# A change to a kernel

A Trainium2 kernel in raw Bass. Each change is traced through the code before it is run; then its result is given, and at the end why.

## The inputs

From the reference program:

~~~python
D_MODEL = 1024
BATCH = 1
SEQ = 128
DEPTH = 2
DEC_BATCH = 1
DEC_SEQ = 512
PAST_LEN = 128
GRID_W = 64
ROPE_BASE = 10000.0
NORM_EPS = 1e-6
NEG_INF = -1e30
QBLOCK = 128
N_BRANCH = 4
BRANCH_W = 256
RET_H = 4
RET_DK = 64
RET_DV = 64
RET_CHUNK = 128
WIN_HQ = 4
WIN_HKV = 2
WIN_HD = 64
WINDOW = 128
WIN_BLOCK = 128
DIFF_H = 4
DIFF_D = 32
DIFF_DV = 2 * DIFF_D
MLA_H = 4
MLA_NOPE = 64
MLA_ROPE = 32
MLA_V = 64
MLA_QRANK = 256
MLA_KVRANK = 128
D_FF = 2816
CONV_W = 3
IN_SPLITS = (RET_H * RET_DK, RET_H * RET_DK, RET_H * RET_DV, RET_H * RET_DV, WIN_HQ * WIN_HD, WIN_HKV * WIN_HD, WIN_HKV * WIN_HD, DIFF_H * 2 * DIFF_D, DIFF_H * 2 * DIFF_D, DIFF_H * DIFF_DV, MLA_QRANK, MLA_KVRANK, MLA_ROPE)
IN_WIDTH = sum(IN_SPLITS)
kernel_name = 'hybrid_diffusion_step'
~~~

The reference program's inputs, by name, type and shape:

~~~text
x_prompt: float32 [1, 128, 1024]
x_sample: float32 [1, 512, 1024]
state_ret: float32 [1, 2, 2, 4, 64, 64]
cache_win_k: float32 [1, 2, 128, 2, 64]
cache_win_v: float32 [1, 2, 128, 2, 64]
cache_diff_k: float32 [1, 2, 128, 4, 64]
cache_diff_v: float32 [1, 2, 128, 4, 64]
cache_mla_ckv: float32 [1, 2, 128, 128]
cache_mla_krope: float32 [1, 2, 128, 32]
c: float32 [1, 1024]
c_ctx: float32 [1024]
w_mod: float32 [2, 1024, 6144]
b_mod: float32 [2, 6144]
g_mix: float32 [2, 1024]
w_in: float32 [2, 1024, 2720]
ret_decay: float32 [2, 2, 4]
win_sink: float32 [2, 4]
diff_lambda: float32 [2, 4, 32]
g_diff: float32 [2, 64]
g_mla_q: float32 [2, 256]
w_mla_uq: float32 [2, 256, 384]
g_mla_kv: float32 [2, 128]
w_mla_ukv: float32 [2, 128, 512]
w_branch: float32 [2, 4, 256, 1024]
w_gate: float32 [2, 1024, 4096]
b_gate: float32 [2, 4096]
w_out: float32 [2, 1024, 1024]
g_ffn: float32 [2, 1024]
w_up: float32 [2, 1024, 5632]
b_up: float32 [2, 5632]
w_conv: float32 [2, 3, 5632]
b_conv: float32 [2, 5632]
w_down: float32 [2, 2816, 1024]
g_final: float32 [1024]
~~~

## The kernel

This version passes the check below. Parts that the changes do not touch are left out, as marked.

~~~python
import math
from contextlib import ExitStack
import numpy as np
import concourse.bass as bass
from concourse import mybir
F32 = mybir.dt.float32
F32R = mybir.dt.float32r
ACT = mybir.ActivationFunctionType
ALU = mybir.AluOpType
AX = mybir.AxisListType
P = 128
D = 1024
KD = D // P
# ... lines 14 to 17 left out
T = TOK // P
NL = LAT // P
HALF = TOK // 2
PAST = 128
KEYS = TOK + PAST
# ... lines 23 to 26 left out
FFT = D_FF // P
BW = 256
# ... lines 29 to 31 left out
BANK = 512
PADDED = TOK + 2
# ... lines 34 to 55 left out
    at, where = 0, {}
# ... lines 57 to 88 left out
MOD_ORDER = [i for p in range(4) for i in (p, p + 4)] + list(range(8, 24))
PAIR_AT = {(g, dh, kh): 4 * g + 2 * dh + kh for g in range(2) for dh in range(2) for kh in range(2)}
def weight_units(li):
    mod = iter(MOD_ORDER[8 if li else 0:])
# ... lines 93 to 103 left out
    for kind, i in MLP:
        units.append((kind, i, True, li))
        if kind == "down" and i in PAIR_AT and li + 1 < DEPTH:
            units.append(("mod", MOD_ORDER[PAIR_AT[i]], False, li + 1))
    return units
ROW_BANK = ((0, 1, 2, 3, 4), (0, 1, 5, 6, 7))
TURN_BANK = {"in": ((2, 3), (1, 4), (3, 5), (6, 7), (4, 5)), "ffn": ((2, 3), (0, 1), (4, 5), (2, 3), (6, 7))}
SWEEPS = ((0, (0, 1, 2)), (1, (0, 1, 2)), (0, (3, 4)), (1, (3, 4)))
TURN_BASE = {(0, "in"): 0, (0, "ffn"): KD, (1, "in"): KD + T, (1, "ffn"): KD + 2 * T}
# ... lines 113 to 115 left out
WHOLE = ((0, 0, CTX), (1, CTX, TOK))
LAYER_UNITS = [weight_units(li) for li in range(DEPTH)]
UNITS = [unit for layer in LAYER_UNITS for unit in layer]
# ... lines 119 to 124 stand in the diff
LOW_BY_VECTOR = [("in", (0, 0)), ("in", (0, 1))]
def part_slots():
    slots, n = [], 0
    for key in SPLIT_KEYS:
        if key == ("up", 0):
            slots.append(WS)
        else:
            slots.append(n % WS)
# ... lines 133 to 136 left out
def part_slot(li, s):
    return WS if SLOT[s] == WS else (SLOT[s] + li * FLIP) % WS
def split_at(li, s):
    return UNIT_AT[(li,) + SPLIT_KEYS[s]]
# ... lines 141 to 147 stand in the diff
for a, (br, t, h) in enumerate(HEADS):
    MAPS += [(a, c) for c in range(2 if br == 2 else 1)]
FIRST_MAP = [next(m for m, (b, _) in enumerate(MAPS) if b == a) for a in range(len(HEADS))]
N_MAPS, N_HEADS = len(MAPS), len(HEADS)
EARLY = 10
def fill_order(br):
    n, at = br - 1, (8, 14, 18)[br - 1]
    gate = lambda c: ("gate", 16 * n + c)
    branch = lambda c: ("branch", 16 * n + c)
    mod, row = (lambda k: ("mod", at + k)), (lambda k: ("mod_row", at + k))
    if br == 1:
        return [[gate(10)], [branch(0), gate(11)], [branch(1)], [branch(2), mod(0)], [row(0), branch(3)], [gate(12)],
                [branch(4), mod(1)], [branch(5), row(1)], [branch(6), mod(2)], [branch(7), row(2)], [branch(8), gate(13)], [branch(9), mod(3)],
                [row(3)], [branch(10)], [branch(11), mod(4)], [branch(12), row(4)], [], [branch(13), mod(5)], [row(5)], [],
# ... lines 162 to 184 left out
    return next(i for i, step in enumerate(FILL[br]) if ("gate", 16 * (br - 1) + 4 * mp + 3) in step)
# ... lines 186 to 200 left out
def build(nc, a, outs):
    (y_prompt, y_sample, o_state, o_win_k, o_win_v, o_diff_k, o_diff_v, o_ckv, o_krope) = outs
    where, n_const = const_at()
    ctx = ExitStack()
    with ctx:
        slab = nc.alloc_sbuf_tensor("slab", [P, (nc.sbuf_usable_end - 1344) // 4], F32)
        top = [1536]
        def at(name, shape, dtype=F32, offset=None):
            size = int(np.prod(shape[1:])) * 4
            if offset is None:
                offset = top[0]
                top[0] += (size + 31) // 32 * 32
            assert offset + size <= nc.sbuf_usable_end - 64, (name, offset + size)
            return nc.alloc_sbuf_tensor_at(name, shape, dtype, offset=offset)
# ... lines 215 to 218 left out
        raw = [at(f"raw{i}", [P, 2048]) for i in range(RAW)]
        w_hi = [at(f"w_hi{i}", [P, 2048], F32R) for i in range(WS)]
        w_lo = [at(f"w_lo{i}", [P, 2048], F32R) for i in range(WS)]
        const = at("const", [P, n_const])
        ones = at("ones", [P, P])
        vcol = at("vcol", [P, 317])
        mcol = at("mcol", [P, 64])
        cond = at("cond", [P, 16])
        cond_c = at("cond_c", [P, KD, 34])
        mod = at("mod", [P, 48, 2])
# ... lines 229 to 244 left out
        st5 = at("st5", [P, 4, 20])
        stat = at("stat", [P, 7, 8])
        eps_c = at("eps_c", [P, 1])
        token = at("token", [P, 1])
        BASE = (top[0] + 31) // 32 * 32
# ... lines 250 to 285 left out
        w_br = at("w_br", [P, 2, D], offset=OTR + 5120)
# ... lines 287 to 291 left out
        mix_hi = at("mix_hi", [P, KD, TOK], F32R, offset=BASE)
        mix_lo = at("mix_lo", [P, KD, TOK], F32R, offset=BASE + 20480)
# ... lines 294 to 299 stand in the diff
        gate_rows = nc.dram_tensor("gate_rows", [DEPTH, 2, 2, D], F32).ap()
        t1 = at("t1", [P, 2, TOK], offset=NT + 5120)
        xn0 = at("xn0", [P, T, D], offset=BASE + 20480)
        xn = at("xn", [P, 2, D], offset=BASE + 57344)
        hn = at("hn", [P, 2, D], offset=BASE + 65536)
        part_out = at("part_out", [P, 2, BANK], offset=BASE + 73728)
        part_down = at("part_down", [P, 2, BANK], offset=BASE + 51392)
        grow = at("grow", [P, 2, D], offset=BASE + 77984)
        mod_turned = at("mod_turned", [P, 4, 32], offset=BASE + 86208)
        gate_row = at("gate_row", [P, BANK], offset=BASE + 85504)
        a_hi = at("a_hi", [P, ACT_SLOTS, PADDED], F32R, offset=BASE)
        a_lo = at("a_lo", [P, ACT_SLOTS, PADDED], F32R, offset=BASE + 25696)
        FB = BASE + 57344
        u_pad = at("u_pad", [P, 2, 2, UB], offset=FB)
        conv = at("conv", [P, 2, PADDED], offset=FB + 10304)
        usig = at("usig", [P, PADDED], offset=FB + 15456)
        act = at("act", [P, PADDED], offset=FB + 18048)
        y_tm = at("y_tm", [P, T, D], offset=BASE + 57344)
        g_fin = at("g_fin", [P, D], offset=H_HI)
        crow = at("crow", [16, P], offset=BASE + 49152)
        def c(name, lo=0, hi=None):
            s, n = where[name]
            return const[:, s + lo:s + (n if hi is None else hi)]
        ident = c("ident")
        ps = ctx.enter_context(nc.psum_tensor("ps", [P, 8 * BANK], F32))
# ... lines 325 to 328 left out
        def mod_col(i):
            return FILL_BANK[("mod", i)] * BANK
# ... lines 331 to 343 left out
            return ap.rearrange("p (a n) -> p a n", a=2)
        BMOD, GMIX, GFFN, BGATE, BUP, BCONV, GDIFF, WCONV = 0, 48, 56, 64, 96, 140, 184, (185, 229, 273)
# ... lines 346 to 357 stand in the diff
        ahead_done = Signal("modulation_ahead", 4)
        mvec_t, mvec_done = Signal("mod_vectors_transposed"), Signal("mod_vectors_ready")
        mod_done, scl_done = Signal("mod_ready", 20), Signal("scale_ready", 5)
        squared, rms_done, rstd_done, xn_done = Signal("row_squares"), Signal("row_rms"), Signal("row_rstd"), Signal("row_normed")
# ... lines 362 to 457 left out
        TAIL = 6 * BANK + 256
# ... lines 459 to 509 left out
        def raw_released(u):
            kind, i, split, li = UNITS[u]
            if split:
                return low_ready(li, SPLIT_KEYS.index((kind, i)))
            if kind == "mod":
                return [(mod_mm, counts(li)(mod_mm, MOD_ORDER.index(i) + 1))]
            return [(mla_mm, counts(li)(mla_mm, {"uq": 5 + T, "ukv": 7 + T + 4 + T + 1}[kind]))]
# ... lines 517 to 545 left out
        def _(sp):
            def load_small(li):
                one = slice(li, li + 1)
                loads = [0]
                def load(dst, src):
                    loads[0] += 1
                    sp.dma_start(dst, src).then_inc(small.sem, 16)
# ... lines 553 to 560 left out
                load(cache[:, 768:896], a["cache_mla_ckv"][0, one].rearrange("l p d -> p (l d)"))
                load(cache[:, 896:928], a["cache_mla_krope"][0, one].rearrange("l p d -> p (l d)"))
                for r in range(2):
# ... lines 564 to 595 stand in the diff
                sp.wait_ge(y_done.sem, t + 1)
                dst = y_prompt.rearrange("b p d -> p b d") if t == 0 else y_sample[:, (t - 1) * P:t * P, :].rearrange("b p d -> p b d")
                sp.dma_start(dst, y_tm[:, t:t + 1, :]).then_inc(y_out.sem, 16)
            sp.wait_ge(y_out.sem, 16 * T)
        @block.gpsimd
        def _(pool):
            for li in range(DEPTH):
                now = counts(li)
                for s in range(2 if li == 0 else 0, N_SPLIT):
                    u = split_at(li, s)
                    n = unit_cols(u) // 2 if s == 0 else unit_cols(u)
# ... lines 607 to 613 stand in the diff
            mm, tr = nc.tensor.matmul, nc.tensor.transpose
            pe.wait_ge(const_in.sem, 48)
            tr(bank(7, 0, 16), crow[:, :], ident[0:16, 0:16]).then_inc(cond_t.sem, 1)
            def turn_vectors(b):
# ... lines 618 to 634 stand in the diff
                        pe.wait_ge(sig.sem, count)
                    _, k, n = unit_shape[split_at(layer, s)]
                    return [w[part_slot(layer, s)][:, 0:k * n].rearrange("p (k n) -> p k n", k=k) for w in (w_hi, w_lo)]
                def product3(outs2, w_hl, w_at, x_hl, x_at, first, final):
                    for q, (wi, xi) in enumerate(((0, 0), (0, 1), (1, 0))):
                        for out, at_ in zip(outs2, x_at):
                            ins = mm(out, w_at(w_hl[wi]), at_(x_hl[xi]), start=first and q == 0, stop=final and q == 2)
                    return ins
                def mod_unit(i):
                    w = raw_unit("mod", i)
# ... lines 645 to 664 left out
                def mod_ahead(n, g):
                    if n % 4 < 2:
                        pe.wait_ge(up_done.sem, now(up_done, min(FFT, sum(UP_GROUPS[g]) + AHEAD)))
                    else:
                        pe.wait_ge(down_read.sem, now(down_read, 2 * T * g + T))
                    if n % 2:
                        sig, count = ahead_read(li + 1, n - 1)
                        pe.wait_ge(sig.sem, count)
                    mod_rows(li + 1, MOD_ORDER[n], ahead_col(n))
                def mod_transpose(i):
                    pe.wait_ge(row_done.sem, now(row_done, i - 7))
                    pe.wait_ge(mod_done.sem, now(mod_done, i - 4))
                    for m in range(2):
                        c0 = mod_t_col(i) + 2 * m
# ... lines 679 to 690 stand in the diff
                    pe.wait_ge(xn_done.sem, ROW_BASE[layer, which] + t + 1)
                    if t >= 2:
                        pe.wait_ge(t1_done.sem, TURN_BASE[layer, which] + t - 1)
                        pe.wait_ge(t1_act.sem, ROW_BASE[layer, which] - T + t - 1)
                    if which == "in" and t == 3:
                        pe.wait_ge(x_down.sem, counts(layer - 1)(x_down, n_down))
                    if which == "ffn" and t == 4:
                        pe.wait_ge(x_out.sem, counts(layer)(x_out, 2 * T))
                    for k in range(KD):
# ... lines 700 to 795 left out
                def attention(br):
                    head0 = 4 * T * (br - 1)
                    for i in range(STEPS):
# ... lines 799 to 809 left out
                        if i < 4 * T and br == 2:
                            a_ = head0 + i
                            _, t, h = HEADS[a_]
# ... lines 813 to 820 left out
                        if i < 4 * T and br == 3:
                            a_ = head0 + i
                            _, t, h = HEADS[a_]
# ... lines 824 to 828 left out
                        if LAG + 1 <= i <= 4 * T + LAG and (i - LAG) % 2 == 0:
                            a_ = head0 + i - LAG - 2
                            _, t, h = HEADS[a_]
# ... lines 832 to 854 left out
                                last = tr(at_, prob(m)[:, j * P:(j + 1) * P], ident)
                            last.then_inc(pt_mm.sem, 1)
                        for item in filling(br, i)[1:]:
# ... lines 858 to 863 stand in the diff
                        turn_channels(k + 2)
                        if k in (0, 1, 3):
                            mod_pair((1, 2, None, 3)[k])
                    behind = {(k, 4): lambda k=k: behind_channel(k) for k in range(KD - 2)}
                    in_product(0, behind=behind)
                else:
                    def turn_rest():
                        pe.wait_ge(t1_done.sem, TURN_BASE[li, "in"] + 4)
                        turn_vectors(7)
# ... lines 873 to 878 stand in the diff
                    pe.wait_ge(z_done.sem, now(z_done, t + 1))
                    if t >= 2:
# ... lines 881 to 1133 left out
                def down_sweep(g, dh, kh, tiles, ks=None):
# ... lines 1135 to 1139 left out
                    for t in tiles:
# ... lines 1141 to 1145 left out
                        if kh == 0 and dh == 1 and t >= 3 and (g, 0, 1) in PAIR_AT and li + 1 < DEPTH:
                            sig, count = ahead_read(li + 1, PAIR_AT[g, 0, 1])
# ... lines 1148 to 1164 left out
                def turn_mod_vectors():
                    pe.wait_ge(rows_in.sem, counts(li + 1)(rows_in, 16 * N_ROWS))
                    tr(bank(7, 0, 64), rows[0:64, 0, :], ident[0:64, 0:64]).then_inc(mvec_t.sem, 1)
                def down_tiles(g, dh, kh):
# ... lines 1169 to 1177 left out
                    if (g, dh, kh) in PAIR_AT and li + 1 < DEPTH:
                        if (g, dh, kh) == (0, 0, 0):
                            pe.wait_ge(up_done.sem, now(up_done, sum(UP_GROUPS[g]) + AHEAD))
# ... lines 1181 to 1191 left out
        def _(sc):
            act_ = nc.scalar.activation
            load_rows(sc, 0)
            sc.wait_ge(cond_raw.sem, 1)
# ... lines 1196 to 1208 stand in the diff
                nxt = [0]
                def round_unit():
                    s = nxt[0]
# ... lines 1212 to 1235 stand in the diff
                def take_row(i):
                    sc.wait_ge(mod_mm.sem, now(mod_mm, i + 1))
                    if i > 9:
                        sc.wait_ge(mod_t.sem, now(mod_t, i - 9))
                    act_(mod_row[:, i % 2, :], ps[:, mod_col(i):mod_col(i) + 256], ACT.Copy).then_inc(row_done.sem, 1)
                def row_rms(which, t, junk):
# ... lines 1242 to 1250 left out
                    act_(junk, x[:, t, :], ACT.Square, accum_out=st5[:, 2, t:t + 1]).then_inc(squared.sem, 1)
                    sc.wait_ge(squared.sem, n)
                    act_(st5[:, 0, t:t + 1], st5[:, 2, t:t + 1], ACT.Sqrt, bias=eps_c[:], scale=1.0 / D).then_inc(rms_done.sem, 1)
                def row_scaled(which, t):
                    sc.wait_ge(rstd_done.sem, ROW_BASE[li, which] + t + 1)
                    act_(xn[:, t % 2, :], x[:, t, :], ACT.Identity, scale=st5[:, 1, t:t + 1]).then_inc(xn_done.sem, 1)
                def root_table():
                    act_(stat[:, 6, 0:1], eps_c[:], ACT.Sqrt)
                def row_modulated(which, t):
                    sc.wait_ge(turn_mm.sem, TURN_BASE[li, which] + t + 1)
                    i, w = (0, 1)[which == "ffn"], min(t, 1)
                    for k in range(KD // 2):
                        src = bank(TURN_BANK[which][t][k // 4], k % 4 * P, k % 4 * P + P)
                        ins = act_(hn[:, t % 2, k * P:(k + 1) * P], src, ACT.Identity, scale=scl[:, i, k, w:w + 1], bias=mod[:, 24 * i + k, w:w + 1])
# ... lines 1265 to 1328 left out
                def take_gate(q):
# ... lines 1330 to 1333 left out
                    dst = gs[:, q % 4, :] if n else acc[:, m, half * HALF:(half + 1) * HALF]
                    act_(dst, bank(FILL_BANK[("gate", q)], 0, HALF), ACT.Tanh, bias=vcol[:, BGATE + 8 * n + m:BGATE + 8 * n + m + 1], scale=0.5)\
                        .then_inc(g_out.sem, 1)
                def attention(br):
                    head0 = 4 * T * (br - 1)
                    for i in range(STEPS):
                        if i >= LAG + 4 and (i - LAG) % 4 == 0:
                            take_heads(br, (i - LAG) // 4 - 1)
                        if i < 4 * T:
                            a_ = head0 + i
                            _, t, h = HEADS[a_]
                            nk = P * len(key_blocks(br, t))
                            for m2 in range(2 if br == 2 else 1):
# ... lines 1347 to 1350 left out
                                bias = stat[:, 1, m % 8:m % 8 + 1]
                                if br == 1:
                                    act_(stat[:, 3, m % 8:m % 8 + 1], sink[:, h:h + 1], ACT.Exp, bias=bias)
                                act_(prob(m)[:, 0:nk], bank(score_bank(m), 0, nk), ACT.Exp, bias=bias, scale=SCALES[br],
                                     accum_out=stat[:, 2, m % 8:m % 8 + 1]).then_inc(exp_done.sem, 1)
                        if LAG <= i < 4 * T + LAG:
# ... lines 1357 to 1367 left out
                            ins = act_(turned(a_).rearrange("p b q -> p (b q)")[:, 0:min(nk, BANK)], bank(pt_bank(br, a_), 0, min(nk, BANK)), ACT.Copy)
                            if nk > BANK:
                                ins = act_(turned(a_)[:, 4, :], ps[:, TAIL:TAIL + P], ACT.Copy)
                            ins.then_inc(pt_done.sem, 1)
# ... lines 1372 to 1383 left out
                act_(dec_t[:, 1, :], dec_t[:, 0, :], ACT.Exp, scale=-1.0)
                act_(dsum[:, 2:4], dsum[:, 0:2], ACT.Exp).then_inc(tab_exp.sem, 1)
                if li:
                    round_unit()
# ... lines 1388 to 1393 stand in the diff
                        act_(decay_f[:, 2 * odd + j, :], c("dpos"), ACT.Exp, scale=lgam[:, h:h + 1])
                        act_(decay_b[:, 2 * odd + j, :], c("dneg"), ACT.Exp, scale=lgam[:, 4 + h:5 + h])
                for r in range(2):
                    for j in range(2):
                        act_(qdec[:, 2 * r + j, :], c("rowb" if r else "rowf"), ACT.Exp, scale=lgam[:, 8 + 2 * r + j:9 + 2 * r + j])
                    act_(kdec[:, r, :], lgam[:, 4 * r:4 * r + 4], ACT.Exp, scale=c("colb" if r else "colf"))
                act_(cdec[:], lgam[:, 8:12], ACT.Exp, scale=float(P)).then_inc(tab_exp.sem, 1)
# ... lines 1401 to 1418 left out
                for t in range(T):
# ... lines 1420 to 1423 left out
                    src = bank(4 + t % 2, 0, BW).rearrange("p (k n) -> p k n", k=2)
# ... lines 1425 to 1436 left out
                for r in range(3):
                    sc.wait_ge(qk_mm.sem, now(qk_mm, r + 1))
                    if r == 2:
                        for half_ in range(2):
                            for g in range(2):
                                ins = act_(wk_t[64 * half_:64 * half_ + 64, g, :], ps[64 * g:64 * g + 64, 2 * BANK:2 * BANK + KEYS], ACT.Copy)
# ... lines 1443 to 1555 left out
                for kind, j in MLP:
                    if kind == "up":
# ... lines 1558 to 1561 left out
                        for part in range(2):
                            bias = vcol[:, BUP + FFT * part + j:BUP + FFT * part + j + 1]
                            u = u_pad[:, j % 2, part, :]
                            edge, b0, b1 = (CUT, s4 + part, s4 + part + 2) if j < 2 else (HALF, s4 + 2 * part, s4 + 2 * part + 1)
                            for d0, b, c0, n in ((1, b0, 0, CTX), (2 + CTX, b0, CTX, edge - CTX), (2 + edge, b1, 0, TOK - edge)):
                                ins = act_(u[:, d0:d0 + n], bank(b, c0, c0 + n), ACT.Identity, bias=bias)
# ... lines 1568 to 1570 left out
                    if kind == "up":
# ... lines 1572 to 1579 left out
                        act_(a_hi[:, j % ACT_SLOTS, :], act[:], ACT.Copy).then_inc(ah_done.sem, 1)
# ... lines 1581 to 1587 left out
        def _(ve):
            V = nc.vector
            tt, ts, stt = V.tensor_tensor, V.tensor_scalar, V.scalar_tensor_tensor
            V.memset(ones[:], 1.0).then_inc(made.sem, 1)
            V.memset(eps_c[:], EPS).then_inc(made.sem, 1)
            V.memset(lam_init[:], LAM0).then_inc(made.sem, 1)
            V.memset(cond_c[:], 0.0).then_inc(made.sem, 1)
            ve.wait_ge(made.sem, 4)
            ve.wait_ge(cond_t.sem, 1)
            V.tensor_copy(cond[:], bank(7, 0, 16)).then_inc(cond_raw.sem, 1)
            ve.wait_ge(cond_sig.sem, 1)
            ve.wait_ge(cond_raw.sem, 1)
            tt(cond[:], cond[:], stat[:, 0:2, :].rearrange("p a b -> p (a b)"), ALU.mult).then_inc(cond_done.sem, 1)
            ve.wait_ge(cond_done.sem, 1)
            cond_k = cond[:].rearrange("p (w k) -> p k w", w=2)
            V.tensor_copy(cond_c[:, :, 2:4], cond_k).then_inc(cond_done.sem, 1)
            step = Steps()
            def take_vectors(li):
                ve.wait_ge(vec_t.sem, counts(li)(vec_t, 1))
                V.tensor_copy(vcol[:], bank(7 if li else 6, 0, 317)).then_inc(vec_done.sem, 1)
# ... lines 1608 to 1623 stand in the diff
                    ve.wait_ge(mod_t.sem, now(mod_t, i - 7))
                    c0 = mod_t_col(i)
                    tt(mod[:, 2 * i:2 * i + 2, :], ps[:, c0:c0 + 4].rearrange("p (m w) -> p m w", m=2),
                       vcol[:, BMOD + 2 * i:BMOD + 2 * i + 2].unsqueeze(2).to_broadcast([P, 2, 2]), ALU.add).then_inc(mod_done.sem, 1)
                def take_ahead(n):
                    ve.wait_ge(mvec_done.sem, li + 2)
                    ve.wait_ge(mod_mm.sem, counts(li + 1)(mod_mm, n + 1))
                    c0, i, half = ahead_col(n), MOD_ORDER[n], slice(2 * (n % 2), 2 * (n % 2) + 2)
                    V.transpose(mod_turned[:, half, :].rearrange("p b r -> p (b r)"), ps[:, c0:c0 + 64]).then_inc(vstep.sem, 1)
                    ve.wait_ge(vstep.sem, step())
                    sig, count = ahead_read(li + 1, n)
                    tt(mod[:, 2 * i:2 * i + 2, :], mod_turned[:, half, 0:2],
                       mcol[:, 2 * i:2 * i + 2].unsqueeze(2).to_broadcast([P, 2, 2]), ALU.add).then_inc(sig.sem, 1)
                    if n % 2:
                        ve.wait_ge(ahead_done.sem, n // 2 + 1)
                        ve.wait_ge(sig.sem, count)
                        scale(0, 2 * (n // 2), 2)
                def take_pair(p):
                    ve.wait_ge(mvec_done.sem, 1)
                    ve.wait_ge(mod_mm.sem, now(mod_mm, 2 * p + 2))
                    c0 = pair_col(p)
                    V.transpose(mod_turned[:].rearrange("p b r -> p (b r)"), ps[:, c0:c0 + P]).then_inc(vstep.sem, 1)
                    ve.wait_ge(vstep.sem, step())
                    for second in range(2):
                        i = p + 4 * second
                        ins = tt(mod[:, 2 * i:2 * i + 2, :], mod_turned[:, 2 * second:2 * second + 2, 0:2],
                                 mcol[:, 2 * i:2 * i + 2].unsqueeze(2).to_broadcast([P, 2, 2]), ALU.add)
                    ins.then_inc(mod_done.sem, 1)
                    ve.wait_ge(mod_done.sem, now(mod_done, p + 1))
                    scale(0, 2 * p, 2)
                def scale(i, k0, n):
# ... lines 1655 to 1657 left out
                def channel_modulated(k):
                    ve.wait_ge(turn_mm.sem, k + 1)
                    for w, c0, c1 in WHOLE:
                        ins = ts(t1[:, k % 2, c0:c1], bank(5, c0, c1), scl[:, 0, k, w:w + 1], mod[:, k, w:w + 1], ALU.mult, ALU.add)
                    ins.then_inc(t1_done.sem, 1)
                def channel_low(k):
                    ve.wait_ge(hh_done.sem, k + 1)
                    tt(h_lo[:, k, :], t1[:, k % 2, :], h_hi[:, k, :].bitcast(F32), ALU.subtract).then_inc(h_done.sem, 1)
                def row_modulated(layer, which, t):
                    ve.wait_ge(turn_mm.sem, TURN_BASE[layer, which] + t + 1)
                    i, w = (0, 1)[which == "ffn"], min(t, 1)
                    for k in range(KD // 2, KD):
                        src = bank(TURN_BANK[which][t][k // 4], k % 4 * P, k % 4 * P + P)
                        ins = ts(hn[:, t % 2, k * P:(k + 1) * P], src, scl[:, i, k, w:w + 1], mod[:, 24 * i + k, w:w + 1], ALU.mult, ALU.add)
                    ins.then_inc(t1_done.sem, 1)
                def row_low(layer, which, t):
                    ve.wait_ge(hh_done.sem, TURN_BASE[layer, which] + t + 1)
                    tt(h_lo[:, :, row_cols(t)], hn[:, t % 2, :].rearrange("p (k n) -> p k n", k=KD), h_hi[:, :, row_cols(t)].bitcast(F32), ALU.subtract)\
                        .then_inc(h_done.sem, 1)
                def norm_rows(layer, which, add, between):
# ... lines 1678 to 1689 left out
                    row_low(layer, which, 1)
                    row_modulated(layer, which, 2)
                    rstd(3)
                    add(4)
                    row_low(layer, which, 2)
                    rstd(4)
                    row_modulated(layer, which, 3)
                    row_low(layer, which, 3)
                    row_modulated(layer, which, 4)
                    row_low(layer, which, 4)
                def low_weights(key, c0, c1, layer):
# ... lines 1701 to 1726 stand in the diff
                    cosv = cos.rearrange("p (t c) -> p t c", t=NL)
                    sinv = sin.rearrange("p (t c) -> p t c", t=NL)
                    for t in range(NL):
                        ready(t + 1)
                        for i in range(4):
                            lo, other = i * w, (i ^ 1) * w
                            ins = tt(tmp[:, t, :, lo:lo + w], zv[:, t, :, other:other + w],
                                     sinv[:, t, lo:lo + w].unsqueeze(1).to_broadcast([P, n, w]), ALU.mult)
                        ins.then_inc(vstep.sem, 1)
                        ve.wait_ge(vstep.sem, step())
                        tt(zv[:, t], zv[:, t], cosv[:, t].unsqueeze(1).to_broadcast([P, n, 4 * w]), ALU.mult).then_inc(vstep.sem, 1)
                        ve.wait_ge(vstep.sem, step())
                        ins = tt(zv[:, t], zv[:, t], tmp[:, t], ALU.add)
                    return ins
                def take_branch(q):
# ... lines 1742 to 1747 left out
                    else:
                        part = gprod[:, half * HALF:(half + 1) * HALF]
                        stt(part, gs[:, q % 4, :], 1.0, bank(FILL_BANK[("branch", q)], 0, HALF), ALU.add, ALU.mult).then_inc(b_read.sem, 1)
# ... lines 1751 to 1753 left out
                        tt(to, to, part, ALU.add).then_inc(acc_sum.sem, 1)
                def attention(br):
                    head0 = 4 * T * (br - 1)
                    def softmax_bias(a_, m2):
                        _, t, h = HEADS[a_]
# ... lines 1759 to 1762 left out
                        if br == 1:
                            masked = [(j, mk) for j, (_, mk) in enumerate(window_blocks(t)) if mk]
                            for j, mk in masked:
                                ins = tt(bank(b, j * P, j * P + P), bank(b, j * P, j * P + P), c(mk), ALU.add)
# ... lines 1767 to 1778 left out
                    def probs_normed(a_):
# ... lines 1780 to 1785 left out
                        if br == 1:
                            tt(stat[:, 5, c0:c0 + 1], den, stat[:, 3, c0:c0 + 1], ALU.add).then_inc(vstep.sem, 1)
                            ve.wait_ge(vstep.sem, step())
                            den = stat[:, 5, c0:c0 + 1]
                        V.reciprocal(rec, den).then_inc(vstep.sem, 1)
                        ve.wait_ge(vstep.sem, step())
                        p = prob(m)[:, 0:nk]
                        if br == 2:
                            p2 = prob(m + 1)[:, 0:nk]
                            ts(p2, p2, stat[:, 4, c0 + 1:c0 + 2], lam[:], ALU.mult, ALU.mult).then_inc(vstep.sem, 1)
                            ve.wait_ge(vstep.sem, step())
                            stt(p, p, stat[:, 4, c0:c0 + 1], p2, ALU.mult, ALU.add).then_inc(norm_done.sem, 1)
                        else:
                            ts(p, p, rec, None, ALU.mult).then_inc(norm_done.sem, 1)
# ... lines 1800 to 1812 left out
                if li:
                    take_vectors(li)
# ... lines 1815 to 1820 stand in the diff
                    ve.wait_ge(vstep.sem, step())
                stt(dec_t[:, 0, :], decay[:], -1.0, decay[:], ALU.mult, ALU.max)
                dl = dlam[:].rearrange("p (a b) n -> p a b n", b=2)
                tt(dprod[:], dl[:, :, 0, :], dl[:, :, 1, :], ALU.mult).then_inc(vstep.sem, 1)
                ve.wait_ge(vstep.sem, step())
                V.tensor_reduce(dsum[:, 0:2], dprod[:], AX.X, ALU.add).then_inc(tab_arg.sem, 1)
                ve.wait_ge(tab_exp.sem, now(tab_exp, 1))
                zc, s_, s2, q_ = (dec_t[:, i_, :] for i_ in (1, 2, 3, 0))
                ts(s2, zc, 2.0, None, ALU.add).then_inc(vstep.sem, 1)
                ve.wait_ge(vstep.sem, step())
                V.reciprocal(q_, s2).then_inc(vstep.sem, 1)
                ve.wait_ge(vstep.sem, step())
                tt(s_, zc, q_, ALU.mult).then_inc(vstep.sem, 1)
                ve.wait_ge(vstep.sem, step())
                tt(s2, s_, s_, ALU.mult).then_inc(vstep.sem, 1)
                ve.wait_ge(vstep.sem, step())
                ts(q_, s2, 1.0 / 19, None, ALU.mult).then_inc(vstep.sem, 1)
# ... lines 1838 to 1843 left out
                ts(s_, decay[:], 0.0, None, ALU.min).then_inc(vstep.sem, 1)
# ... lines 1845 to 1848 left out
                tt(lam[:], lam[:], lam_init[:], ALU.subtract).then_inc(vstep.sem, 1)
# ... lines 1850 to 2080 left out
~~~

## The check

Each version is built for the chip and then run in the instruction-level simulator with its race detector on. The run must end, and the outputs must be finite and agree with the reference within bounds. A version can fail by a data race, a semaphore race, a deadlock, NaN or inf, wrong values, a read of memory that it has not written, or a refusal by the build. The simulator fills memory that was never written with NaN and refuses most reads of bytes that still belong to an earlier tile.

## Change 1, to the kernel above

~~~diff
--- before.py
+++ after.py
@@ -119,6 +119,17 @@
 UNIT_AT = {(li, kind, i): u for u, (kind, i, _, li) in enumerate(UNITS)}
 RAW = 3
 WS = 2
+EARLY_HOME = {("mod", 1): RAW, ("mod", 5): RAW + 1, ("mod", 3): RAW + 2, ("mod", 7): RAW + 3}
+def unit_homes():
+    homes, ring = [], 0
+    for kind, i, _, li in UNITS:
+        if li == 0 and (kind, i) in EARLY_HOME:
+            homes.append(EARLY_HOME[kind, i])
+        else:
+            homes.append(ring % RAW)
+            ring += 1
+    return homes
+HOME = unit_homes()
 SPLIT_KEYS = [(kind, i) for kind, i, split, _ in LAYER_UNITS[0] if split]
 assert SPLIT_KEYS == [(kind, i) for kind, i, split, _ in LAYER_UNITS[1] if split]
 N_SPLIT = len(SPLIT_KEYS)
@@ -141,7 +152,9 @@
 def unit_loads(u):
     return 2 if UNITS[u][0] == "up" else 1
 def loaded_count(u):
-    return 16 * sum(unit_loads(v) for v in range(u % RAW, u + 1, RAW))
+    return 16 * sum(unit_loads(v) for v in range(u + 1) if HOME[v] == HOME[u])
+def unit_before(u):
+    return next((v for v in range(u - 1, -1, -1) if HOME[v] == HOME[u]), None)
 HEADS = [(br, t, h) for br in (1, 2, 3) for t in range(T) for h in range(4)]
 PROBS = {1: 4, 2: 6, 3: 4}
 MAPS = []
@@ -294,6 +307,7 @@
         sig = at("sig", [P, 2, TOK], offset=BASE + 57344)
         w_hi.append(at("w_hi_up", [P, 2048], F32R, offset=BASE + 40960))
         w_lo.append(at("w_lo_up", [P, 2048], F32R, offset=BASE + 49152))
+        raw += [at(f"raw_early{i}", [P, 2048], offset=BASE + o) for i, o in enumerate((40960, 49152, 0, 8192))]
         o3_hi, o3_lo = at("o3_hi", [P, 2, TOK], F32R, offset=OTR), at("o3_lo", [P, 2, TOK], F32R, offset=OR)
         w3_hi, w3_lo = at("w3_hi", [P, 2, D], F32R, offset=BASE + 49152), at("w3_lo", [P, 2, D], F32R, offset=OTR + 5120)
         x_saved = nc.dram_tensor("x_saved", [P, T, D], F32).ap()
@@ -346,12 +360,13 @@
         class Signal:
             def __init__(self, name, per_layer=1):
                 self.sem, self.per = ctx.enter_context(nc.semaphore(name)), per_layer
-        raw_loaded = [Signal(f"raw_loaded{i}") for i in range(RAW)]
+        raw_loaded = [Signal(f"raw_loaded{i}") for i in range(RAW + len(EARLY_HOME))]
         hi_done, lo_done, lo_vec = Signal("w_high_ready", N_SPLIT), Signal("w_low_ready"), Signal("w_low_by_vector")
         half_mm = Signal("in_first_half", 6)
         N_ROWS, N_SMALL = 10, 15
         rows_in, small = Signal("rows_loaded", 16 * N_ROWS), Signal("small_loaded", 16 * N_SMALL)
-        start_loaded, const_in, made = Signal("start_loaded"), Signal("const_loaded"), Signal("constants_made")
+        start_loaded = [Signal(f"start_loaded{t}") for t in range(T)]
+        const_in, tables_in, made = Signal("const_loaded"), Signal("tables_loaded"), Signal("constants_made")
         cond_t, cond_raw, cond_sig, cond_done = (Signal(n) for n in ("cond_t", "cond_raw", "cond_sigmoid", "cond_ready"))
         vec_t, vec_done = Signal("vectors_transposed"), Signal("vectors_ready")
         mod_mm, (row_done, mod_t) = Signal("mod_product", 24), (Signal(n, 16) for n in ("mod_row_ready", "mod_transposed"))
@@ -564,32 +579,37 @@
                     for j in range(2):
                         load(state0[:, r, j, :], a["state_ret"][0, one, r, 2 * j:2 * j + 2].rearrange("l e d v -> (l e d) v"))
                 assert loads[0] == N_SMALL, loads
-            sp.dma_start(const[:], a["const"]).then_inc(const_in.sem, 16)
+            sp.dma_start(const[:, 0:P], a["const"][:, 0:P]).then_inc(const_in.sem, 16)
             sp.dma_start(crow[0:8, :], a["c_ctx"].rearrange("(k p) -> k p", p=P)).then_inc(const_in.sem, 16)
             sp.dma_start(crow[8:16, :], a["c"].rearrange("b (k p) -> (b k) p", p=P)).then_inc(const_in.sem, 16)
-            sp.dma_start(x[:, 0:1, :], a["x_prompt"].rearrange("b p d -> p b d")).then_inc(start_loaded.sem, 16)
-            sp.dma_start(x[:, 1:T, :], a["x_sample"].rearrange("b (t p) d -> p (b t) d", p=P)).then_inc(start_loaded.sem, 16)
+            def load_start():
+                sp.dma_start(x[:, 0:1, :], a["x_prompt"].rearrange("b p d -> p b d")).then_inc(start_loaded[0].sem, 16)
+                for t in range(1, T):
+                    sp.dma_start(x[:, t:t + 1, :], a["x_sample"][:, (t - 1) * P:t * P, :].rearrange("b p d -> p b d")).then_inc(start_loaded[t].sem, 16)
             for li in range(DEPTH):
                 now = counts(li)
                 one = slice(li, li + 1)
                 for kind, i, _, wl in LAYER_UNITS[li]:
                     u = UNIT_AT[wl, kind, i]
+                    if li == 0 and (kind, i) == ("in", (0, 0)):
+                        load_start()
                     if li == 0 and (kind, i) == ("in", (1, 0)):
                         load_small(0)
+                        sp.dma_start(const[:, P:n_const], a["const"][:, P:n_const]).then_inc(tables_in.sem, 16)
                     if li + 1 < DEPTH and (kind, i) == ("up", 8):
                         sp.wait_ge(up_mm.sem, now(up_mm, 2))
                         load_rows(sp, li + 1)
                         load_small(li + 1)
                     src, k, n = unit_source(kind, i, wl)
-                    dst = raw[u % RAW][:, 0:k * n].rearrange("p (k n) -> p k n", k=k)
-                    if u >= RAW:
-                        for sig, count in raw_released(u - RAW):
+                    dst = raw[HOME[u]][:, 0:k * n].rearrange("p (k n) -> p k n", k=k)
+                    if unit_before(u) is not None:
+                        for sig, count in raw_released(unit_before(u)):
                             sp.wait_ge(sig.sem, count)
                     for part in range(unit_loads(u)):
                         if kind == "up":
-                            sp.dma_start(dst[:, :, part * P:(part + 1) * P], src[:, :, part]).then_inc(raw_loaded[u % RAW].sem, 16)
+                            sp.dma_start(dst[:, :, part * P:(part + 1) * P], src[:, :, part]).then_inc(raw_loaded[HOME[u]].sem, 16)
                         else:
-                            sp.dma_start(dst, src).then_inc(raw_loaded[u % RAW].sem, 16)
+                            sp.dma_start(dst, src).then_inc(raw_loaded[HOME[u]].sem, 16)
             sp.wait_ge(up_mm.sem, DEPTH * up_mm.per)
             sp.dma_start(g_fin[:], a["g_final"].unsqueeze(0).to_broadcast([P, D])).then_inc(gfin.sem, 16)
             for t in range(T):
@@ -607,7 +627,7 @@
                     pool.wait_ge(hi_done.sem, now(hi_done, s + 1))
                     for c0 in range(0, n, 512):
                         c1 = min(n, c0 + 512)
-                        ins = nc.gpsimd.tensor_tensor(w_lo[part_slot(li, s)][:, c0:c1], raw[u % RAW][:, c0:c1], w_hi[part_slot(li, s)][:, c0:c1].bitcast(F32), ALU.subtract)
+                        ins = nc.gpsimd.tensor_tensor(w_lo[part_slot(li, s)][:, c0:c1], raw[HOME[u]][:, c0:c1], w_hi[part_slot(li, s)][:, c0:c1].bitcast(F32), ALU.subtract)
                     ins.then_inc(lo_done.sem, 1)
         @block.tensor
         def _(pe):
@@ -618,17 +638,15 @@
                 for s, (n, c0) in enumerate(((96, 0), (89, 96), (88, 185), (44, 273))):
                     last = tr(bank(b, c0, c0 + n), rows[0:n, s, :], ident[0:n, 0:n])
                 last.then_inc(vec_t.sem, 1)
-            pe.wait_ge(rows_in.sem, 16 * N_ROWS)
-            turn_vectors(6)
             pe.wait_ge(cond_done.sem, 2)
             pe.wait_ge(made.sem, 4)
             for li in range(DEPTH):
                 now = counts(li)
                 def raw_unit(kind, i=0, layer=li):
                     u = UNIT_AT[layer, kind, i]
-                    pe.wait_ge(raw_loaded[u % RAW].sem, loaded_count(u))
+                    pe.wait_ge(raw_loaded[HOME[u]].sem, loaded_count(u))
                     _, k, n = unit_shape[u]
-                    return raw[u % RAW][:, 0:k * n].rearrange("p (k n) -> p k n", k=k)
+                    return raw[HOME[u]][:, 0:k * n].rearrange("p (k n) -> p k n", k=k)
                 def split_unit(kind, i, layer=li):
                     s = SPLIT_KEYS.index((kind, i))
                     for sig, count in low_ready(layer, s):
@@ -679,12 +697,13 @@
                         last = mm(ps[:, c0:c0 + 2], mod_row[:, i % 2, m * P:(m + 1) * P], c("fold", 0, 2), start=True, stop=True)
                     last.then_inc(mod_t.sem, 1)
                 def turn_channels(k):
-                    pe.wait_ge(xn_done.sem, T)
                     if k == 0:
                         pe.wait_ge(vec_done.sem, 1)
                     if k:
                         pe.wait_ge(t1_done.sem, k)
                     for t in range(T):
+                        if k == 0:
+                            pe.wait_ge(xn_done.sem, t + 1)
                         last = tr(bank(5, t * P, t * P + P), xn0[:, t, k * P:(k + 1) * P], ident)
                     last.then_inc(turn_mm.sem, 1)
                 def turn_rows(layer, which, t):
@@ -858,6 +877,8 @@
                             fill(item)
                 if li == 0:
                     mod_pair(0)
+                    pe.wait_ge(rows_in.sem, 16 * N_ROWS)
+                    turn_vectors(6)
                     turn_channels(0)
                     turn_channels(1)
                     def behind_channel(k):
@@ -873,6 +894,8 @@
                     first_product({(0, 2): lambda: turn_rows(li, "in", 3), (1, 0): lambda: turn_rows(li, "in", 4), (1, 1): turn_rest})
                     pe.wait_ge(vec_done.sem, now(vec_done, 1))
                 in_product(1)
+                if li == 0:
+                    pe.wait_ge(tables_in.sem, 16)
                 pe.wait_ge(z_done.sem, now(z_done, T + 3))
                 fill(("gate", 0))
                 for t in range(T):
@@ -1196,13 +1219,11 @@
             act_(stat[:, 0:2, :].rearrange("p a b -> p (a b)"), cond[:], ACT.Sigmoid).then_inc(cond_sig.sem, 1)
             sc.wait_ge(made.sem, 4)
             act_(stat[:, 6, 0:1], eps_c[:], ACT.Sqrt)
-            sc.wait_ge(start_loaded.sem, 32)
-            for t in range(T + 1):
-                if t < T:
-                    act_(xn0[:, t, :], x[:, t, :], ACT.Square, accum_out=st5[:, 2, t:t + 1]).then_inc(squared.sem, 1)
-                if t:
-                    sc.wait_ge(squared.sem, t)
-                    act_(st5[:, 0, t - 1:t], st5[:, 2, t - 1:t], ACT.Sqrt, bias=eps_c[:], scale=1.0 / D).then_inc(rms_done.sem, 1)
+            for t in range(T):
+                sc.wait_ge(start_loaded[t].sem, 16)
+                act_(xn0[:, t, :], x[:, t, :], ACT.Square, accum_out=st5[:, 2, t:t + 1]).then_inc(squared.sem, 1)
+                sc.wait_ge(squared.sem, t + 1)
+                act_(st5[:, 0, t:t + 1], st5[:, 2, t:t + 1], ACT.Sqrt, bias=eps_c[:], scale=1.0 / D).then_inc(rms_done.sem, 1)
             for li in range(DEPTH):
                 now = counts(li)
                 one = slice(li, li + 1)
@@ -1212,24 +1233,24 @@
                     nxt[0] += 1
                     u = split_at(li, s)
                     n = unit_cols(u)
-                    sc.wait_ge(raw_loaded[u % RAW].sem, loaded_count(u))
+                    sc.wait_ge(raw_loaded[HOME[u]].sem, loaded_count(u))
                     if slot_before(s) is not None:
                         sig, count = parts_released(slot_before(s))
                         sc.wait_ge(sig.sem, now(sig, count))
                     elif li:
                         sig, count = parts_released(max(q for q in range(N_SPLIT) if part_slot(li - 1, q) == part_slot(li, s)))
                         sc.wait_ge(sig.sem, counts(li - 1)(sig, count))
-                    act_(w_hi[part_slot(li, s)][:, 0:n], raw[u % RAW][:, 0:n], ACT.Copy).then_inc(hi_done.sem, 1)
+                    act_(w_hi[part_slot(li, s)][:, 0:n], raw[HOME[u]][:, 0:n], ACT.Copy).then_inc(hi_done.sem, 1)
                 def round_quarter(q):
                     s = nxt[0]
                     u = split_at(li, s)
                     n = unit_cols(u) // 4
                     if q == 0:
-                        sc.wait_ge(raw_loaded[u % RAW].sem, loaded_count(u))
+                        sc.wait_ge(raw_loaded[HOME[u]].sem, loaded_count(u))
                         if slot_before(s) is not None:
                             sig, count = parts_released(slot_before(s))
                             sc.wait_ge(sig.sem, now(sig, count))
-                    ins = act_(w_hi[part_slot(li, s)][:, q * n:(q + 1) * n], raw[u % RAW][:, q * n:(q + 1) * n], ACT.Copy)
+                    ins = act_(w_hi[part_slot(li, s)][:, q * n:(q + 1) * n], raw[HOME[u]][:, q * n:(q + 1) * n], ACT.Copy)
                     if q == 3:
                         ins.then_inc(hi_done.sem, 1)
                         nxt[0] += 1
@@ -1388,6 +1409,7 @@
                 take_z(0)
                 round_unit()
                 sc.wait_ge(tab_arg.sem, now(tab_arg, 2))
+                sc.wait_ge(tables_in.sem, 16)
                 for odd in range(2):
                     for j in range(2):
                         h = 2 * j + odd
@@ -1608,16 +1630,9 @@
                 ve.wait_ge(vec_done.sem, counts(li)(vec_done, 1))
                 ts(vcol[:, BGATE:BGATE + 32], vcol[:, BGATE:BGATE + 32], 0.5, None, ALU.mult).then_inc(vstep.sem, 1)
                 ve.wait_ge(vstep.sem, step())
-            take_vectors(0)
-            V.tensor_copy(mcol[:], vcol[:, 0:64]).then_inc(mvec_done.sem, 1)
             def row_rstd(n, t):
                 ve.wait_ge(rms_done.sem, n)
                 V.reciprocal(st5[:, 1, t:t + 1], st5[:, 0, t:t + 1]).then_inc(rstd_done.sem, 1)
-            ve.wait_ge(start_loaded.sem, 32)
-            for t in range(T):
-                row_rstd(t + 1, t)
-                ve.wait_ge(rstd_done.sem, t + 1)
-                ts(xn0[:, t, :], x[:, t, :], st5[:, 1, t:t + 1], None, ALU.mult).then_inc(xn_done.sem, 1)
             for li in range(DEPTH):
                 now = counts(li)
                 def take_mod(i):
@@ -1701,26 +1716,32 @@
                     s = SPLIT_KEYS.index(key)
                     u = split_at(layer, s)
                     ve.wait_ge(hi_done.sem, counts(layer)(hi_done, s + 1))
-                    tt(w_lo[part_slot(layer, s)][:, c0:c1], raw[u % RAW][:, c0:c1], w_hi[part_slot(layer, s)][:, c0:c1].bitcast(F32), ALU.subtract)\
+                    tt(w_lo[part_slot(layer, s)][:, c0:c1], raw[HOME[u]][:, c0:c1], w_hi[part_slot(layer, s)][:, c0:c1].bitcast(F32), ALU.subtract)\
                         .then_inc(lo_vec.sem, 1)
                 def mixer_norm():
-                    take_pair(0)
+                    for t in range(T):
+                        if t == 3:
+                            take_vectors(0)
+                            V.tensor_copy(mcol[:], vcol[:, 0:64]).then_inc(mvec_done.sem, 1)
+                        if t == 4:
+                            take_pair(0)
+                        row_rstd(t + 1, t)
+                        ve.wait_ge(start_loaded[t].sem, 16)
+                        ve.wait_ge(rstd_done.sem, t + 1)
+                        ts(xn0[:, t, :], x[:, t, :], st5[:, 1, t:t + 1], None, ALU.mult).then_inc(xn_done.sem, 1)
                     ve.wait_ge(scl_done.sem, 1)
                     channel_modulated(0)
                     low_weights(("in", (0, 0)), 0, 512, 0)
+                    channel_low(0)
                     channel_modulated(1)
-                    channel_low(0)
                     low_weights(("in", (0, 0)), 512, 2048, 0)
                     for k in range(2, KD + 1):
-                        if k % 2:
-                            channel_modulated(k)
-                            channel_low(k - 1)
-                        else:
-                            channel_low(k - 1)
-                            if k < KD:
+                        channel_low(k - 1)
+                        if k < KD:
+                            if k % 2 == 0:
                                 take_pair(k // 2)
                                 ve.wait_ge(scl_done.sem, k // 2 + 1)
-                                channel_modulated(k)
+                            channel_modulated(k)
                         if k == 4:
                             low_weights(("in", (0, 1)), 0, 2048, 0)
                 def rope(zv, n, w, cos, sin, tmp, ready):
@@ -1815,6 +1836,7 @@
                 else:
                     mixer_norm()
                 ve.wait_ge(small.sem, now(small, 16 * N_SMALL))
+                ve.wait_ge(tables_in.sem, 16)
                 for odd in range(2):
                     half_ = slice(64 * odd, 64 * odd + 64)
                     V.tensor_copy(decay[half_, 8:12], decay[half_, 0:8].rearrange("p (c e) -> p e c", e=2)[:, odd]).then_inc(vstep.sem, 1)
~~~

### Trace

1. The diff, hunk by hunk.
- `EARLY_HOME`, `unit_homes`, `HOME`: mod 1, 5, 3, 7 of layer 0 get homes 3, 4, 5, 6; every other unit goes round a ring of 3.
- `loaded_count`, `unit_before`: counted per home.
- `raw += ...`: four 8192-byte tiles at BASE + 40960, 49152, 0, 8192.
- Signals: `raw_loaded` grows to 7; `start_loaded` becomes 5 semaphores; `tables_in` is new.
- SP: `const` is loaded in two parts, x per row tile; the reuse wait applies only if `unit_before(u)` exists.
- Pool: index by `HOME`.
- PE: `turn_vectors(6)` moves after `mod_pair(0)`; `xn_done` is waited per tile; a `tables_in` wait is added.
- ACT: per-tile x waits, squares and roots paired, `HOME`, `tables_in`.
- VE: row normalisation, `take_vectors(0)` and the `mcol` copy move into `mixer_norm`; the channel order changes; `tables_in` is added.

2. Home arithmetic. MOD_ORDER starts 0, 4, 1, 5, 2, 6, 3, 7. mod 0 gets home 0, mod 4 home 1, mod 1 home 3, mod 5 home 4. The first occupant of each home has `unit_before(u)` equal to None, so SP issues its DMA with no release wait. A ring unit with a predecessor waits on that predecessor's `raw_released`, for mod 0 `mod_mm` at 1. `loaded_count` sums loads over the same home, so the first early load waits for 16 on its own semaphore. An up unit's two DMAs are waited for by their full total. The count arithmetic closes.

3. Who else owns the early tiles' bytes at start-up? `xn0` occupies BASE + 20480 to 40960 (5 × 1024 × 4 = 20480 bytes), so it lies clear of 0..16384 and of 40960..57344. `w_hi_up` and `w_lo_up` share 40960 and 49152, but are written only for up 0, long after mod 1 and 5 are consumed. `mix_hi` starts at 0 and is a later product. One more name remains: `crow = at("crow", [16, P], offset=BASE + 49152)`, 512 bytes on partitions 0 to 15.

4. Is `crow` dead before mod 5 lands at BASE + 49152? `crow` is written by two SP DMAs, each with `.then_inc(const_in.sem, 16)`. It is read by PE: `pe.wait_ge(const_in.sem, 48)` then `tr(bank(7, 0, 16), crow[:, :], ident[0:16, 0:16])`. SP itself never waits for `const_in` or `cond_t` in the printed lines. After the `crow` DMAs it enters the unit loop; `raw_early1` is the destination of mod 5, and `unit_before` for it is None.

So nothing in that unit's own issue orders it after the transpose. The Trainium skill's DMA page says two DMAs on one queue are not ordered in their writes, and that only the completion semaphore orders them. Both pairs are therefore open: `crow` DMA write against mod 5 DMA write, and PE read of `crow` against mod 5 DMA write.

5. Could an earlier SP wait cover it? Only a ring unit with a predecessor waits, so a fourth ring unit would have to precede mod 5. It would wait for `mod_mm` ≥ 1, and mod products on PE follow the `crow` transpose in program order. The lines that order the units (93 to 103) are left out. The consumption order gives evidence: PE does `mod_pair(0)`, then `in_product(0)` with `mod_pair(1)` behind channel 0; VE needs pair 1 at k = 2 and the low part of in (0, 1) only at k = 4.

An order such as mod 0, mod 4, in (0, 0), mod 1, mod 5 uses ring homes 0, 1, 2 and then early homes 3, 4. No unit up to mod 5 has a predecessor, and no wait occurs. Only in (0, 1) or a later unit ahead of mod 5 would change that. The hazard stands on the likely order, but not certainly.

6. mod 3 and mod 7 at BASE + 0 and 8192. `rows`, read later now by `turn_vectors(6)`, has an unprinted address; so have the small tiles. No finding from these lines.

7. Deadlock of the new VE order? At t = 3, VE waits `vec_t`; PE reaches `turn_vectors(6)` after `mod_pair(0)`, which needs loads and `cond_done`, already given. At t = 4, `take_pair(0)` needs `mod_mm` 2, already passed by PE. `turn_channels(0)` waits `vec_done` 1 and `xn_done` 1..5, all supplied. `turn_channels(1)` waits `t1_done` 1, given by `channel_modulated(0)`; `channel_low(0)` waits `hh_done` 1, which needs that t1.

At k = 2, `take_pair(1)` needs `mod_mm` 4: PE's `turn_channels(2)` needs `t1_done` 2, given before the loop, and channel 0's product needs `h_done` 1. At k = 6, `take_pair(3)` needs the `mod_pair(3)` behind channel 3; its `turn_channels(5)` needs `t1_done` 5, given at k = 4. No cycle in the printed lines.

8. At k = 8 only `channel_low(7)` runs. The slot reuse is ordered.

9. Tables: `const[:, 0:P]` must hold `ident`; the layout is left out. `c("fold")` on PE is used in `mod_transpose`, in filling work after the PE wait on `tables_in`; ACT's `dpos` and VE's later tables follow their own waits of 16. The x tiles: ACT waits 16 on `start_loaded[t]` before Square, VE likewise before scaling, and the in-place scaling of `xn0` follows the `squared` and root chain. These close.

10. Weighing. The one fault followed to its end is mod 5's unguarded DMA into `crow`'s bytes. A detector working from orderings would report it although `crow` was loaded much earlier in time. The values would probably remain right, so a race is the expected first failure. The remaining doubt is the hidden unit order. The forecast is a data race at `crow`.

Verdict before the run: it fails with a data race (chance of passing: 27 in 100).

### Result

The version failed with a data race.

~~~text
RaceCondition: Single-core race (core 0)
WRITE(raw_early1_142) without proper synchronization with prior op READ(crow_166) which is PE instruction #1, but this WRITE is only synchronized with PE instructions through #0. The current op is SDMA packets on HWDGE queue of SP (qSPDynamicHW) engines 0,1,2,3,4,5,6,7,8,9,10,11,12,13,14,15 (#12 on engine 0).
Prior Instruction I-1276 :  PE Matmult wait:S[const_loaded]>=48 out=[dt.float32@ps_set+3584:[[4096, 128], [1, 16]]] in=[dt.float32@const_60_set:[[1928, 16], [1, 16]], dt.float32@crow_166_set:[[128, 16], [1, 128]]] start_tensor_calc=True stop_tensor_calc=True is_transpose=True tile_size=(32, 128) tile_position=(0, 0)  update:S[cond_t]++1
Current Instruction I-182 :  SP DMACopy out=[dt.float32@raw_early1_142_set:[[2048, 128], [256, 8], [1, 256]]] in=[dt.float32@in_w_mod_set+1280:[[6144, 128], [786432, 8], [1, 256]]] queue=qSPDynamicHW mode=Copy oob_is_err=True cce_op=AluOpType.bypass single_packet=False ant_dge_precooked=True  update:S[raw_loaded4]+=16
~~~

## Trying a fix

Step 4 found this: `READ(crow_166)` is PE's transpose updating `cond_t`; `WRITE(raw_early1_142)` is SP's mod 5 load, updating `raw_loaded4`. SP must wait for `cond_t` at 1 before that load, which covers both `crow` pairs. The other printed early tiles do not touch `crow`.

~~~diff
--- before.py
+++ after.py
@@ -603,4 +603,6 @@
                     src, k, n = unit_source(kind, i, wl)
                     dst = raw[HOME[u]][:, 0:k * n].rearrange("p (k n) -> p k n", k=k)
+                    if (wl, kind, i) == (0, "mod", 5):
+                        sp.wait_ge(cond_t.sem, 1)
                     if unit_before(u) is not None:
                         for sig, count in raw_released(unit_before(u)):
~~~

The transpose follows PE's wait for `const_in` at 48, so `cond_t` at 1 orders mod 5's write after both `crow` writes and the read. PE needs only loads already issued, so no circular wait arises. The early home stays in use. The remaining risk is a second overlap hidden behind this report: mod 3 and mod 7 land at `BASE` and `BASE + 8192`, where left-out tiles may lie, and `pair_col` is not printed. Chance of passing: 77 in 100.

The patched version passed the check.

The run confirms that SP's wait for `cond_t` at 1 closes the report and adds no deadlock; the patched version was not run on a chip. It cures the fault and keeps the early home. It gives up some overlap: the mod 5 load, and what SP issues behind it, cannot start before the transpose ends. The forecast's left-out tiles at `BASE` were a guess. Placing `crow` or `raw_early1` on bytes that nothing else uses at that time would be another repair.

## Why change 1 failed

A load into a tile with no earlier unit still needs an order after the earlier reads and writes of any other tile on its bytes. Engines synchronize only through semaphores, as the Trainium skill's overview states.

Before the change the ring used three `raw` tiles allocated from `top`, away from `crow`. On a chip the DMA may land before the transpose reads; whether the two would in fact collide was not run.

The trace in hindsight. Step 4 decided it. Step 3 is incomplete where it says that one more name remains: `a_hi`, `a_lo`, `w3_hi` and `part_down` are also printed over early bytes, for later use, and the passing run reported none of them.

Step 9 is wrong in one word: the scaling `ts(xn0[:, t, :], x[:, t, :], ...)` is not in place, since it reads `x` and overwrites what Square left in `xn0`. The order it claims still holds, because `rms_done` follows `squared`.

Step 5's unit order rested on left-out lines; the result settles that no wait ahead of mod 5 ordered it after the transpose. The message does not name step 4's other pair, the `crow` DMA against the mod 5 DMA. The patched version orders both. Its pass agrees, in the simulator, with the closings in steps 7 to 9, and it reports no conflict at the `rows` address that step 6 left open.

To carry over. When a change gives a load a new buffer whose first use skips the release wait, list every tile that overlaps its bytes, short-lived start-up tiles included, and find what orders their earlier reads and writes before the load.
